# A change to a kernel

A Trainium2 kernel in raw Bass. Each change is traced through the code before it is run; then its result is given, and at the end why.

## The inputs

From the reference program:

~~~python
D_MODEL = 1024
BATCH = 1
SEQ = 512
DEPTH = 4
N_MIXERS = 3
EXPAND = 2
D_INNER = EXPAND * D_MODEL
POOL_WINDOWS = (2, 4, 8, 16)
N_POOL_GROUPS = len(POOL_WINDOWS)
POOL_GROUP = D_INNER // N_POOL_GROUPS
CONV_WIDTH = 3
N_HEADS = 16
QK_NOPE_DIM = 128
QK_ROPE_DIM = 64
V_HEAD_DIM = D_INNER // N_HEADS
Q_LORA_RANK = 384
KV_LORA_RANK = 256
MLA_IN_DIM = Q_LORA_RANK + KV_LORA_RANK + QK_ROPE_DIM + D_INNER
ATTN_SCALE = (QK_NOPE_DIM + QK_ROPE_DIM) ** -0.5
ROPE_BASE = 10000.0
Q_BLOCK = 128
NORM_EPS = 1e-6
MAX_POS_OFFSET = 1024
N_POOL = (DEPTH + 2) // 3
N_CONV = (DEPTH + 1) // 3
N_MLA = DEPTH // 3
DEPTH_2 = 2
CHUNK = 64
EPS = 1e-6
ROPE_THETA = 10000.0
SB_HEAD_DIM = 64
SB_WIDTH = D_MODEL // 2
SB_HEADS = SB_WIDTH // SB_HEAD_DIM
DF_HEAD_DIM = 64
DF_WIDTH = D_MODEL - SB_WIDTH
DF_HEADS = DF_WIDTH // (2 * DF_HEAD_DIM)
MIX_WIDTH = SB_WIDTH + DF_WIDTH
PROJ_WIDTH = 3 * SB_WIDTH + 3 * DF_WIDTH
D_FF = 4 * D_MODEL
_drawn_inputs = setup_inputs
def setup_inputs(seed=0):
    out = dict(first_inputs(seed))
    for name, value in second_inputs(seed + 1).items():
        if name != "x":
            out[name + "_2"] = value
    return out
def setup_inputs(seed=0):
    import zlib
    import numpy as np
    out = dict(_drawn_inputs(seed))
    spreads = {}
    factors = {'pool_scale': 3.173,
     'mla_norm': 8.0,
     'mla_q_norm': 8.0,
     'mla_kv_norm': 8.0,
     'attn_norm_2': 4.046,
     'subln_norm_2': 7.638,
     'lam_q2_2': 8.0,
     'mlp_norm_2': 3.677,
     'final_norm_2': 2.827}
    for name, (base, spread) in spreads.items():
        noise = np.random.default_rng([zlib.crc32(name.encode()), seed]).standard_normal(out[name].shape)
        drawn = base * np.exp(spread * noise) if base else spread * noise
        out[name] = __import__('jax').numpy.asarray(drawn.astype(out[name].dtype))
    for name, factor in factors.items():
        out[name] = (out[name] * factor).astype(out[name].dtype)
    return out
~~~

## The kernel

This version passes the check below. Parts that the changes do not touch are left out, as marked.

~~~python
import itertools
import math
from contextlib import ExitStack
import numpy as np
import concourse.bass as bass
from concourse import mybir
F32 = mybir.dt.float32
F32R = mybir.dt.float32r
I32 = mybir.dt.int32
ALU = mybir.AluOpType
ACT = mybir.ActivationFunctionType
AXX = mybir.AxisListType.X
S = 512
NT = 8
WN = 1024
NRAW = 4
NSPLIT = 3
# ... lines 18 to 38 left out
C_ID, C_ONE, C_CAUS, C_CHUNK, C_INV, C_CNT, C_SGN, C_EPS = (
# ... lines 40 to 53 left out
    ('wo', 0, 1), ('wo', 0, 2), ('wo', 0, 3), ('wo', 1, 0), ('wo', 1, 1), ('wo', 1, 2), ('wo', 1, 3))
LAYER_BANKS = (
    0, 1, 2, 3, 4, 0, 1, 2, 3, 1, 0, 4, 2, 3, 0, 1, 4, 2, 3, 0, 1, 2, 4, 3, 0, 0, 3, 4, 1, 2, 0, 1, 2, 3, 4, 0, 1,
# ... lines 57 to 62 stand in the diff
class Quiet:
    def said(self, *a, **k):
        return self
    matmul = transpose = activation = copy = preload_act_table_set = tensor_tensor = said
    scalar_tensor_tensor = tensor_scalar = tensor_copy = tensor_reduce = reciprocal = memset = said
    dma_start = wait_ge = then_inc = said
class Engine:
    def __init__(self, handle, sems):
        self.do = handle
        self.sems = sems
        self.past = {}
    def wait_ge(self, name, value):
        if value > self.past.get(name, 0):
            self.past[name] = value
            self.do.wait_ge(self.sems[name], value)
class Counts:
    def __init__(self, sems):
        self.sems = sems
        self.total = dict.fromkeys(SEMS, 0)
        self.value = {}
        self.known = None
    def mark(self, name, *results, by=1):
        self.total[name] += by
        for r in results:
            assert r not in self.value or r[0] in ("accfree", "wfree", "stored", "dup"), r
            self.value[r] = (name, self.total[name])
        return self.sems[name], by
    def at(self, *result):
        if self.known is None:
            return "act", 0
        return self.known[result]
def unit_table(D):
    units, index, lows = [], {}, False
    def add(key, src, ncol, dup=False):
        index[key] = len(units)
        units.append([src, ncol, dup])
    flips = []
    def low(on):
        flips.append((len(units), on))
# ... lines 102 to 115 left out
    for i2 in range(8):
        for i in (2 * i2, 2 * i2 + 1):
            for off, nm in ((16, "cc"), (32, "ch"), (0, "cb"), (48, "cz")):
# ... lines 119 to 172 left out
        for at, now in flips:
# ... lines 174 to 244 left out
def program(nc, D, out):
    ctx = ExitStack()
    with ctx:
# ... lines 248 to 252 left out
        YH = [sb(f"yh{i}", S, F32R) for i in range(8)]
        YL = [sb(f"yl{i}", S, F32R) for i in range(8)]
        G = [sb(f"g{i}", S, F32R) for i in range(20)]
        SETS = [[sb(f"s1{i}", 1280), sb(f"s2{i}", 1280), sb(f"pth{i}", 1280, F32R), sb(f"ptl{i}", 1280, F32R)]
                for i in range(2)]
        S1, S2, PTH, PTL = SETS[0]
        raw = [sb(f"raw{i}", WN) for i in range(NRAW)]
        WH = [sb(f"wh{i}", WN, F32R) for i in range(NSPLIT)]
        WL = [sb(f"wl{i}", WN, F32R) for i in range(NSPLIT)]
# ... lines 262 to 264 left out
        ACC = sb("acc", S)
# ... lines 266 to 269 left out
        onesr = sb("onesr", 128, F32R)
# ... lines 271 to 274 left out
        PS = [ctx.enter_context(nc.psum_tensor(f"ps{i}", [128, S], F32)) for i in range(8)]
# ... lines 276 to 278 left out
        def f(ap):
            return ap.bitcast(F32)
        ident = const[:, C_ID:C_ID + 128]
        ones = const[:, C_ONE:C_ONE + 128]
# ... lines 283 to 290 left out
        def temp(*key):
            n = temps[key][0]
            return TF[n][:, PAD:PAD + S]
        def shifted(key, d):
            return TF[temps[key][0]][:, PAD - d:PAD + S - d]
        place = {}
        def ps(*key):
            return PS[place.get(key, 0)]
        def dqk(h):
            return (((YH[4], YL[4]), (YH[5], YL[5])), ((YH[6], YL[6]), (YH[7], YL[7])),
# ... lines 301 to 307 stand in the diff
        QH, QLO, KVH, KVL, KRH, KRL = G[0:3], G[3:6], G[6:8], G[8:10], G[10], G[11]
        qh, ql, kh, kl = G[12:16]
        RQ = G[16:18]
        X1, X2 = SETS[1][0:2]
        QF = (X1[:, 0:S], X1[:, S:2 * S], X2[:, 0:S])
        Z3 = (S2[:, 0:S], S2[:, S:2 * S], X2[:, S:2 * S])
        KVF = (S1[:, 0:S], S1[:, S:2 * S])
        PROB = (S1, X1)
        CD, CR2 = X1[:, 0:S], X1[:, S:2 * S]
        POS, TURNS = X2[:, 0:S], X2[:, S:2 * S]
        vh, vl = SETS[1][2], SETS[1][3]
        PZ = (S1[:, 0:S], S1[:, S:2 * S], S2[:, 0:S], S2[:, S:2 * S])
        CV = (S1[:, 0:S], S1[:, S:2 * S])
        CB = (S2[:, 0:S], S2[:, S:2 * S])
        R1 = SETS[1][0][:, 0:S]
        XT = [(b[:, 0:S], b[:, S:2 * S]) for b in (SL, GA, GB)] + [(COS[:, :], SIN[:, :])]
# ... lines 324 to 329 stand in the diff
            return ("acc", use, {"kv": 1, "q": 2}.get(use, 7 if isinstance(use, int) else 0))
        NORMS = ("pool_norm0", "conv_norm", "mla_norm", "pool_norm1", "attn_norm0", "mlp_norm0", "attn_norm1",
                 "mlp_norm1")
        def pe_program(handle, c):
# ... lines 334 to 336 left out
            def use(i, key):
                if ring[1][i] is not None:
# ... lines 339 to 346 left out
            def unit_ready(n):
                pe.wait_ge(*at("wlo", n))
# ... lines 349 to 352 left out
                return pe.do.matmul(o, ll, rh_, start=False, stop=stop)
            def gemm8(key, h, l, ready=None, norm=None):
                n = unit[key]
# ... lines 356 to 362 stand in the diff
                    cc = slice(k * 128, k * 128 + 128)
                    mm = mm3(b[:, :], wh[:, cc], wl[:, cc], h[k][:, :], l[k][:, :], k == 0, k == 7)
                mm.then_inc(*mark("group", ("mm",) + key, ("wfree", n)))
            def xgemm(st, *key, first=False, norm=None):
                gemm8(key, XH, XL, (lambda k: ("xl", st, k)) if first else None, norm)
            def out_proj(name, rb, first=0):
                for m in range(first, 8):
# ... lines 370 to 375 stand in the diff
                    *mark("group", ("mm", "rs", use), ("accfree", use)))
            def row_squares(use, src=None):
                b = bank("rr", use)
                src = ACC if src is None else src
                for i in range(4):
                    mm = pe.do.matmul(b[:, i:i + 1], src[:, i * 128:i * 128 + 128], ones[:, 0:1], start=True, stop=True)
                mm.then_inc(*mark("group", ("mm", "rr", use), ("accfree", use)))
            def first_pair(st, keys, rows):
# ... lines 384 to 386 left out
                for k in rows:
                    pe.wait_ge(*at("xh", st, k))
                    cc = slice(k * 128, k * 128 + 128)
# ... lines 390 to 392 left out
                for key, n, (wh, wl), b in zip(keys, ns, ws, bs):
                    for k in rows:
                        pe.wait_ge(*at("xl", st, k))
                        cc = slice(k * 128, k * 128 + 128)
                        mm = pe.do.matmul(b[:, :], wh[:, cc], XL[k][:, :], start=False, stop=k == rows[-1])
                    mm.then_inc(*mark("group", ("mm",) + key, ("wfree", n)))
            def opening():
                keys = [("u", 0, 0, 0), ("u", 0, 0, 1)]
                bs = [bank(*key) for key in keys]
                def part(u, k, w, xs, start=False, stop=False):
                    cc = slice(k * 128, k * 128 + 128)
                    return pe.do.matmul(bs[u][:, :], w[:, cc], xs[k][:, :], start=start, stop=stop)
                for u, ks in ((0, (0, 1)), (1, (0, 1, 2))):
                    pe.wait_ge(*at("whi", u))
                    for k in ks:
                        pe.wait_ge(*at("xh", 0, k))
                        part(u, k, WH[u], XH, start=k == 0)
                        if u == 0:
                            pe.wait_ge(*at("wlo", u))
# ... lines 412 to 414 left out
                pe.wait_ge(*at("wlo", 1))
# ... lines 416 to 422 left out
                for k in range(8):
                    pe.wait_ge(*at("xl", 0, k))
                    for u in range(2):
                        mm = part(u, k, WH[u], XL, stop=k == 7)
                        if k == 7:
                            mm.then_inc(*mark("group", ("mm",) + keys[u], ("wfree", u)))
            def pool_layer(j, st):
                for g in range(4):
                    if j == 0 and g == 0:
# ... lines 432 to 438 stand in the diff
                        n = unit["grp", j, g, i2]
                        wh, wl = unit_ready(n)
                        for ii in range(2):
                            b = bank("grp", j, g, 2 * i2 + ii)
                            for k in range(4):
                                if i2 == 0 and ii == 0:
                                    pe.wait_ge(*at("gl", j, g, k))
                                cc = slice(k * 256 + ii * 128, k * 256 + ii * 128 + 128)
                                gh, gl = G[(g % 2) * 8 + k], G[(g % 2) * 8 + 4 + k]
                                mm = mm3(b[:, :], wh[:, cc], wl[:, cc], gh[:, :], gl[:, :], k == 0, k == 3)
                            mm.then_inc(*mark("group", ("mm", "grp", j, g, 2 * i2 + ii), ("wfree", n)))
                    if g % 2:
                        out_proj(f"po{j}", g // 2)
            def conv_layer():
# ... lines 453 to 461 stand in the diff
                        out_proj("co", i2 // 4)
            def turn_probs(src, key):
                for kbs, k0, n in TP:
# ... lines 465 to 471 left out
                    mm.then_inc(*mark("group", ("mm", "tp") + key + (kbs[0],)))
            def weigh_v(key, col, PH, PL, VH, VL):
                b = bank("pv", *key)
                for kb in range(4):
                    cc = slice(KOFF[kb], KOFF[kb] + 512 - 128 * kb)
                    mm = mm3(b[:, kb * 128:512], VH(kb, col), VL(kb, col), PH[:, cc], PL[:, cc], kb == 0, kb == 3)
                mm.then_inc(*mark("group", ("mm", "pv") + key))
            def mla_layer():
                def q_up(key, n, cols):
                    wh, wl = unit_ready(n)
                    b = bank(*key)
                    for k, c0 in enumerate(cols):
                        cc = slice(c0, c0 + 128)
                        mm = mm3(b[:, :], wh[:, cc], wl[:, cc], QH[k][:, :], QLO[k][:, :], k == 0, k == 2)
                    mm.then_inc(*mark("group", ("mm",) + key, ("wfree", n)))
                def k_up(h, n, c0):
                    wh, wl = unit_ready(n)
                    b = bank("kn", h)
                    for k in range(2):
                        cc = slice(c0 + k * 128, c0 + k * 128 + 128)
                        mm = mm3(b[:, :], wh[:, cc], wl[:, cc], KVH[k][:, :], KVL[k][:, :], k == 0, k == 1)
                    mm.then_inc(*mark("group", ("mm", "kn", h), ("wfree", n)))
# ... lines 494 to 500 left out
                def v_pair(h, halves=range(2)):
                    n = unit["vk", h]
                    wh, wl = unit_ready(n)
                    for half in halves:
# ... lines 505 to 511 left out
                        mm.then_inc(*mark("group", ("mm", "vv", h, half), ("wfree", n)))
                def nope(o, qb):
                    qc, n = slice(qb * 128, qb * 128 + 128), 128 * (qb + 1)
                    mm3(o, qh[:, qc], ql[:, qc], kh[:, 0:n], kl[:, 0:n], True, False)
                def rope(o, h, qb):
                    qc, n = slice(qb * 128, qb * 128 + 128), 128 * (qb + 1)
# ... lines 518 to 522 left out
                def scores(h):
# ... lines 524 to 531 left out
                    rope(b01[:, 128:384], h, 1).then_inc(*mark("group", ("mm", "sc", h, 16)))
                    rope(b2[:, 0:384], h, 2).then_inc(*mark("group", ("mm", "sc", h, 32)))
                    rope(b3[:, :], h, 3).then_inc(*mark("group", ("mm", "sc", h, 34)))
# ... lines 535 to 540 left out
                def out_part(m, ks):
# ... lines 542 to 548 left out
                    if ks[-1] == 7:
                        mm.then_inc(*mark("group", ("mm", "mo", 1, m), ("wfree", n)))
# ... lines 551 to 606 left out
            def second_layer(l):
                st = 4 + 2 * l
                def v_part(which, part, half):
                    n = unit["v", l, which, part, half]
                    wh, wl = unit_ready(n)
                    for tb in range(4):
# ... lines 613 to 615 left out
                        tc = slice(tb * 128, tb * 128 + 128)
                        for kk in range(4):
# ... lines 618 to 620 left out
                            cc = slice(kk * 256, kk * 256 + 256)
# ... lines 622 to 624 left out
                        if tb == 3:
                            done.append(("wfree", n))
                        if done:
                            mm.then_inc(*mark("group", *done))
                def norms():
                    ring[0] = home[4:8]
                    sum_squares(st)
                    row_squares(st)
                    if l == 0:
                        b = bank("rs", "ob")
                        pe.wait_ge(*at("obsq", 7))
                        pe.do.matmul(b[:, :], ones, OB[:, :], start=True, stop=True).then_inc(
                            *mark("group", ("mm", "rs", "ob")))
                        row_squares("ob", OB)
                    ring[0] = planned
                def proj(*key):
# ... lines 641 to 651 stand in the diff
                        for kb in kbs:
# ... lines 653 to 659 stand in the diff
                        if len(kbs) == 2:
                            o = b[:, 0:512].rearrange("p (a c) -> p a c", a=2)[:, :, 0:128]
                            cover = hidden[:, :].rearrange("p (a c) -> p a c", a=1).to_broadcast([128, 2, 128])
                        pe.do.matmul(o, identr[:, :], cover, start=False, stop=True).then_inc(
                            *mark("group", ("mm", "ss", l, h, kbs[0])))
                def sb_between(h):
                    for n, (kbs, k0, width) in enumerate(GR):
# ... lines 667 to 669 left out
                        for kb in reversed(kbs):
                            for jb in range(kb, 4):
                                lhs = trir if jb == kb else onesr
                                c0 = KOFF[kb] - k0
                                o = b[:, c0 + 128 * (jb - kb):c0 + 512 - 128 * kb]
                                cc = slice(KOFF[jb], KOFF[jb] + 512 - 128 * jb)
                                pe.do.matmul(o, lhs[:, :], SBH[:, cc], start=jb == kb, stop=False)
                                mm = pe.do.matmul(o, lhs[:, :], SBL[:, cc], start=False, stop=jb == 3)
                        mm.then_inc(*mark("group", ("mm", "sb", l, h, kbs[0])))
                def sb_pv(h):
# ... lines 680 to 683 left out
                    weigh_v((l, "s", h), slice(p * 128, p * 128 + 128), SBH, SBL,
                            lambda kb, col: VH[kb][:, col], lambda kb, col: VL[kb][:, col])
                def df_scores(h, base):
                    (q_h, q_l), (k_h, k_l) = dqk(h)
                    pe.wait_ge(*at("t1split", l, "dq", h))
                    pe.wait_ge(*at("t1split", l, "dk", h))
                    for qb in DF_QBS[base]:
                        qc, n = slice(qb * 128, qb * 128 + 128), 128 * (qb + 1)
                        c0 = 128 if qb == 1 else 0
                        b0, b1 = [ps("ds", l, h, 0, m) if qb == 1 else bank("ds", l, h, qb, m) for m in range(2)]
                        lo, hi = slice(0, 64), slice(64, 128)
# ... lines 695 to 700 left out
                    mm.then_inc(*mark("group", ("mm", "ds", l, h, base)))
# ... lines 702 to 712 left out
                def wo(half, m, parts=(0, 1, 2, 3)):
# ... lines 714 to 721 left out
                    if parts[-1] == 3:
                        mm.then_inc(*mark("group", ("mm", "wo", l, half, m), ("wfree", n)))
# ... lines 724 to 759 left out
            def turn_x(tb, half):
# ... lines 761 to 765 left out
                mm.then_inc(*mark("group", ("mm", "ox", tb, half)))
            def last_product():
                for half in range(2):
                    bs = [bank("ft", half, tb) for tb in range(4)]
                    for kps in ((0,), (1,), (2, 3)) if half else ((0,), (1,), (2,), (3,)):
# ... lines 771 to 775 left out
                        for i, tb in steps:
# ... lines 777 to 782 left out
                            if k == 7:
                                done = [("mm", "ft", half, tb)] + ([("wfree", n) for n in ns] if tb == 3 else [])
                                mm.then_inc(*mark("group", *done))
                        if kps[-1] < 3:
                            mm.then_inc(*mark("group", ("wfree", ns[0])))
# ... lines 788 to 800 left out
        def own_temp(e, at, *key):
            before = temps[key][1]
            if before is not None:
                e.wait_ge(*at("tfree", *before))
            return temp(*key)
        QUARTERS = ((0, 32), (32, 0), (64, 96), (96, 64))
        def act_program(handle, c):
# ... lines 808 to 810 left out
            def weights(n):
                while made[0] <= min(n, len(units) - 1):
                    k = made[0]
                    _, ncol, dup, _ = units[k]
                    act.wait_ge(*at("raw", k))
                    if k >= NSPLIT:
                        act.wait_ge(*at("wfree", k - NSPLIT))
                    r, h = raw[k % NRAW], WH[k % NSPLIT]
                    if dup:
# ... lines 820 to 822 left out
                        act.do.activation(hv[:, :, 1, :], rv, ACT.Copy).then_inc(*mark("whi", ("whi", k)))
                    else:
                        act.do.activation(h[:, 0:ncol], r[:, 0:ncol], ACT.Copy).then_inc(*mark("whi", ("whi", k)))
# ... lines 826 to 828 left out
            def high(dst, src, need, done, scale=None):
                act.wait_ge(*at(*need))
                if scale is None:
                    act.do.activation(dst, src, ACT.Copy).then_inc(*mark("act", done))
                else:
                    act.do.activation(dst, src, ACT.Copy, scale=scale).then_inc(*mark("act", done))
            def square(use, k, src, need):
                act.wait_ge(*at(*need))
                if k == 0:
                    if acc_before(use):
                        act.wait_ge(*at(*acc_before(use)))
                    act.do.activation(ACC[:, :], src, ACT.Square).then_inc(*mark("act", ("acc", use, 0)))
                else:
                    t = own_temp(act, at, "sq", use, k)
# ... lines 843 to 848 stand in the diff
                    act.do.activation(t, b[:, :], ACT.Ln, scale=1.0 / n).then_inc(
                        *mark("act", ("root", use), ("psfree", "rs", use)))
                else:
                    act.do.activation(t, b[:, :], ACT.Sqrt, bias=eps, scale=1.0 / n).then_inc(
                        *mark("act", ("root", use), ("psfree", "rs", use)))
                if log:
                    dst = own_temp(act, at, "rs", *use[1:])
                    act.wait_ge(*at("root", use))
                    act.do.activation(dst, t, ACT.Exp, scale=-0.5).then_inc(
                        *mark("act", ("rstd", use), ("tfree",) + rt_key(use)))
            def root_rows(use, col):
                b = ps("rr", use)
                act.wait_ge(*at("mm", "rr", use))
                act.do.activation(small[:, col + 4:col + 8], b[:, 0:4], ACT.Sqrt, bias=eps, scale=1.0 / 1024).then_inc(
                    *mark("act", ("rootr", use), ("psfree", "rr", use)))
            def x_high(st, m):
                high(XH[m][:, :], x[m][:, :], ("x", st, m), ("xh", st, m), vcol(NORMS[st], m))
# ... lines 866 to 917 left out
            def conv_layer(done):
                for i2 in range(8):
                    for i in (2 * i2, 2 * i2 + 1):
# ... lines 921 to 924 left out
                        act.wait_ge(*at("ch", i))
                        if i > 1:
                            act.wait_ge(*at("cb", i - 2))
                        act.do.activation(CV[i % 2], temp("ch", i), ACT.Copy, scale=vcol("conv_w2", i)).then_inc(
# ... lines 929 to 1078 left out
            def between(m):
# ... lines 1080 to 1089 left out
                high(XH[m][:, :], x[m][:, :], ("xf", m), ("xh", 4, m), vcol("attn_norm0", m))
            def second_layer(l, done):
                st = 4 + 2 * l
                def v_high(which, part):
                    for tb in range(4):
                        act.wait_ge(*at("rows", l))
                        high(VS[which][0][tb][:, part * 256:part * 256 + 256],
# ... lines 1097 to 1114 left out
                def plain(nm, p):
                    qs, _, ks = sqk(p)
                    t = temp("pj", l, nm, p)
                    if p > 1:
                        act.wait_ge(*at("mm", "ss", l, 3 if p == 2 else 5, 0))
                    if nm == "sk":
                        high(ks[0][0:64, :], t[0:64, :], ("pj", l, nm, p), ("plhx", l, p))
                        high(ks[1][64:128, :], t[64:128, :], ("pj", l, nm, p), ("plh", l, nm, p))
                        return
                    if p == 3:
                        act.wait_ge(*at("mm", "ds", l, 2, 16))
                    high(qs[1][:, :], t, ("pj", l, nm, p), ("plh", l, nm, p))
                    act.wait_ge(*at("plh", l, nm, p))
# ... lines 1128 to 1138 stand in the diff
                def rot(nm, h):
                    if h == 2:
                        act.wait_ge(*at("mm", "ss", l, 3, 0) if nm == "dq" else at("mm", "ds", l, 0, 16))
                    if h == 3:
                        act.wait_ge(*at("mm", "ds", l, 1, 16))
                    high(dqk(h)[0 if nm == "dq" else 1][0][:, :], temp("t1", l, nm, h), ("t1", l, nm, h),
                         ("t1h", l, nm, h))
                def soft(h):
                    if h:
                        act.wait_ge(*at("bpl", l, h - 1, 0))
                    for kbs, k0, n in GR:
                        act.wait_ge(*at("mm", "ss", l, h, kbs[0]))
                        act.do.activation(SA[:, k0:k0 + n], ps("ss", l, h, kbs[0])[:, 0:n], ACT.Abs).then_inc(
                            *mark("act", ("abs", l, h, kbs[0])))
                    for kbs, k0, n in GR:
                        act.wait_ge(*at("abs", l, h, kbs[0]))
                        act.do.activation(SA[:, k0:k0 + n], SA[:, k0:k0 + n], ACT.Exp, scale=-1.0).then_inc(
                            *mark("act", ("sexp", l, h, kbs[0])))
                    for kbs, k0, n in GR:
                        act.wait_ge(*at("sexp", l, h, kbs[0]))
                        act.do.activation(SA[:, k0:k0 + n], SA[:, k0:k0 + n], ACT.Ln, bias=1.0).then_inc(
                            *mark("act", ("soft", l, h, kbs[0])))
                def keep(h):
                    if h:
                        act.wait_ge(*at("mm", "pv", l, "s", h - 1))
                    for kbs, k0, n in GR:
                        high(SBH[:, k0:k0 + n], SA[:, k0:k0 + n], ("kept", l, h, kbs[0]), ("kph", l, h, kbs[0]))
                def weights_of(h):
                    act.wait_ge(*at("mm", "sb", l, h, 0))
                    for kbs, k0, n in GR:
                        act.wait_ge(*at("logw", l, h, kbs[0]))
                        act.do.activation(SA[:, k0:k0 + n], SA[:, k0:k0 + n], ACT.Exp).then_inc(
                            *mark("act", ("wexp", l, h, kbs[0])))
                        high(SBH[:, k0:k0 + n], SA[:, k0:k0 + n], ("wexp", l, h, kbs[0]), ("bph", l, h, kbs[0]))
                def sb_out(h):
                    p, e = h // 2, h % 2
                    rr = slice(64 * e, 64 * e + 64)
# ... lines 1176 to 1191 left out
                def df_turn(h):
                    turn_high(DFH, (l, h), None, ("mm", "pv", l, "d", h - 1) if h else None)
                def df_out(h):
                    if h:
                        act.wait_ge(*at("yl", "wo", l, 4 + h - 1))
                    else:
                        act.wait_ge(*at("mm", "rr", "ob") if l == 0 else at("yl", "wo", 0, 7))
# ... lines 1199 to 1204 left out
                def df_high(h):
                    if h in (1, 2):
                        act.wait_ge(*at("mm", "ds", l, h + 1, 16))
                    high(YH[4 + h][:, :], OB[:, :], ("on", l, h), ("yh", "wo", l, 4 + h))
# ... lines 1209 to 1215 left out
                v_high(0, 0)
                taking('sk', l, 0)
                plain("sq", 0)
                taking('v', l, 0, 1, 0)
                plain("sk", 0)
                taking('dq', l, 0)
                soft(0)
                double(0)
                keep(0)
                taking('v', l, 0, 1, 1)
                turned("dq", 0)
                v_high(0, 1)
                taking('dk', l, 0)
# ... lines 1229 to 1231 left out
                taking('sq', l, 1)
                rot("dk", 0)
                taking('dk', l, 1)
                plain("sq", 1)
                soft(1)
                df_exp(0, 34)
                keep(1)
                double(1)
                sb_out(0)
                turned("dk", 1)
                taking('sk', l, 1)
                taking('dk', l, 2)
                plain("sk", 1)
# ... lines 1245 to 1390 left out
        def dve_program(handle, c):
# ... lines 1392 to 1396 left out
            def weights(n):
                while made[0] <= min(n, len(units) - 1):
                    k = made[0]
                    made[0] += 1
                    _, ncol, dup, on_pool = units[k]
                    if on_pool:
                        continue
                    dve.wait_ge(*at("whi", k))
                    r, h, lo = raw[k % NRAW], WH[k % NSPLIT], WL[k % NSPLIT]
                    if dup:
                        hv = h[:, 0:2 * ncol].rearrange("p (k d c) -> p k d c", d=2, c=64)
                        lv = lo[:, 0:2 * ncol].rearrange("p (k d c) -> p k d c", d=2, c=64)
                        rv = r[:, 0:ncol].rearrange("p (k c) -> p k c", c=64)
                        dve.do.tensor_tensor(lv[:, :, 0, :], rv, f(hv[:, :, 0, :]), ALU.subtract)
                        dve.do.tensor_tensor(lv[:, :, 1, :], rv, f(hv[:, :, 1, :]), ALU.subtract).then_inc(
                            *mark("wlo", ("wlo", k)))
                    else:
                        dve.do.tensor_tensor(lo[:, 0:ncol], r[:, 0:ncol], f(h[:, 0:ncol]), ALU.subtract).then_inc(
                            *mark("wlo", ("wlo", k)))
            def taking(*key):
                weights(unit[key] + LOOK)
            def low(dst, src, h, need, *done):
                dve.wait_ge(*at(*need))
                dve.do.tensor_tensor(dst, src, f(h), ALU.subtract).then_inc(*mark("dve", *done))
            def low_scaled(dst, src, h, scale, need, *done):
# ... lines 1422 to 1427 stand in the diff
            def recip_rows(use, *done):
                dve.wait_ge(*at("rootr", use))
                dve.do.reciprocal(small[:, 0:4], small[:, 4:8]).then_inc(*mark("dve", *done))
# ... lines 1431 to 1441 left out
            def out_proj(name, rb, st=None, first=0):
                for m in range(first, 8):
                    taking(name, rb, m)
                    add_out(m, (name, rb, m), ("x", name, rb, m) if st is None else ("x", st, m))
                    if st is not None and st != "mid" and st < 8:
# ... lines 1447 to 1519 left out
            def conv_layer():
                for i2 in range(8):
                    for i in (2 * i2, 2 * i2 + 1):
# ... lines 1523 to 1533 left out
                        dve.wait_ge(*at("mm", "ch", i))
                        dve.wait_ge(*at("psfree", "cc", i))
                        dve.do.tensor_tensor(t, ps("ch", i)[:, :], CD, ALU.mult).then_inc(
# ... lines 1537 to 1539 left out
                        dve.do.scalar_tensor_tensor(a, shifted(("ch", i), 1), vcol("conv_w1", i), a, ALU.mult,
                                                    ALU.add).then_inc(*mark("dve"))
                        dve.wait_ge(*mine())
                        dve.do.scalar_tensor_tensor(a, shifted(("ch", i), 2), vcol("conv_w0", i), a, ALU.mult,
                                                    ALU.add).then_inc(*mark("dve", ("cv0", i), ("tfree", "ch", i)))
# ... lines 1545 to 1754 left out
            def second_layer(l):
# ... lines 1756 to 1770 left out
                def norms():
# ... lines 1772 to 1778 left out
                    for n, o, r, key in ((0, t, R1, ("rs", "ob")), (1, small[:, 4:8], small[:, 0:4], ("rr", "ob"))):
                        dve.wait_ge(*at("mm", *key))
                        dve.wait_ge(*mine())
                        dve.do.tensor_tensor(o, ps(*key)[:, 0:4 if n else S], r, ALU.mult).then_inc(
# ... lines 1783 to 1785 left out
                def both_norms():
# ... lines 1787 to 1789 left out
                    for n, o, r, dst, done in (
                            (0, t, R1, R[:, :], (("rstdr",), ("tfree", "both"))),
# ... lines 1792 to 1800 left out
                def v_low(which, part):
                    for tb in range(4):
                        cc = slice(part * 256, part * 256 + 256)
# ... lines 1804 to 1808 left out
                def project(nm, k):
                    t = own_temp(dve, at, "pj", l, nm, k)
                    dve.wait_ge(*at("rstdr")) if l == 0 else dve.wait_ge(*at("rstd", st))
                    if nm == "sq":
                        dve.wait_ge(*at("mm", nm, l, k))
                        dve.do.scalar_tensor_tensor(t, ps(nm, l, k)[:, :], 0.125, R[:, :], ALU.mult, ALU.mult).then_inc(
                            *mark("dve", ("psfree", nm, l, k), ("pj", l, nm, k)))
                    else:
                        scaled(t, st, (nm, l, k), ("pj", l, nm, k))
                def plain(nm, k):
                    qs, q_l, ks = sqk(k)
                    t = temp("pj", l, nm, k)
                    if nm == "sk":
                        low(ks[0][64:128, :], t[0:64, :], ks[0][0:64, :], ("plhx", l, k), ("plx", l, k))
# ... lines 1823 to 1829 stand in the diff
                def rot(nm, h):
                    dh, dl = dqk(h)[0 if nm == "dq" else 1]
                    low(dl[:, :], temp("t1", l, nm, h), dh[:, :], ("t1h", l, nm, h), ("t1split", l, nm, h),
                        ("tfree", "t1", l, nm, h))
                def soft(h):
                    for kbs, k0, n in GR:
                        a = SA[:, k0:k0 + n]
                        src = ps("ss", l, h, kbs[0])[:, 0:n]
                        dve.wait_ge(*at("soft", l, h, kbs[0]))
                        dve.do.scalar_tensor_tensor(SL[:, k0:k0 + n], src, 0.0, a, ALU.min, ALU.subtract).then_inc(
# ... lines 1840 to 1843 left out
                def keep(h):
                    for kbs, k0, n in GR:
                        low(SBL[:, k0:k0 + n], SA[:, k0:k0 + n], SBH[:, k0:k0 + n], ("kph", l, h, kbs[0]),
                            ("kpl", l, h, kbs[0]))
                def between(h):
                    for kbs, k0, n in GR:
                        dve.wait_ge(*at("mm", "sb", l, h, kbs[0]))
                        dve.do.tensor_tensor(SA[:, k0:k0 + n], SL[:, k0:k0 + n], ps("sb", l, h, kbs[0])[:, 0:n],
                                             ALU.subtract).then_inc(
                            *mark("dve", ("logw", l, h, kbs[0]), ("psfree", "sb", l, h, kbs[0])))
                def weights_of(h):
                    for kbs, k0, n in GR:
                        low(SBL[:, k0:k0 + n], SA[:, k0:k0 + n], SBH[:, k0:k0 + n], ("bph", l, h, kbs[0]),
                            ("bpl", l, h, kbs[0]))
                def sb_out(h):
                    p, e = h // 2, h % 2
                    rr = slice(64 * e, 64 * e + 64)
                    low(YL[p][rr, :], ps("pv", l, "s", h)[rr, :], YH[p][rr, :], ("yh", "wo", l, p, e),
# ... lines 1862 to 1906 left out
                def df_norm(h):
                    dve.wait_ge(*at("rstd", ("df", l, h)))
                    dve.wait_ge(*at("lamgs", l))
                    dve.do.scalar_tensor_tensor(OB[:, :], OB[:, :], GS, temp("rs", l, h), ALU.mult, ALU.mult).then_inc(
# ... lines 1911 to 2113 left out
        def pool_program(handle, c):
# ... lines 2115 to 2119 left out
            def weights(n):
                while made[0] <= min(n, len(units) - 1):
                    k = made[0]
                    made[0] += 1
                    _, ncol, dup, on_pool = units[k]
                    if not on_pool:
                        continue
                    pool.wait_ge(*at("whi", k))
                    r, h, lo = raw[k % NRAW], WH[k % NSPLIT], WL[k % NSPLIT]
# ... lines 2129 to 2135 left out
                    else:
                        pool.do.tensor_tensor(lo[:, 0:ncol], r[:, 0:ncol], f(h[:, 0:ncol]), ALU.subtract).then_inc(
# ... lines 2138 to 2140 left out
            def add_square(use, k):
                pool.wait_ge(*at("sqt", use, k))
                pool.wait_ge(*at("acc", use, k - 1))
                pool.do.tensor_tensor(ACC[:, :], ACC[:, :], temp("sq", use, k), ALU.add).then_inc(
# ... lines 2145 to 2330 left out
        def sp_program(handle, c):
# ... lines 2332 to 2334 left out
            def weights(n):
                while made[0] <= min(n, len(units) - 1):
                    k = made[0]
                    made[0] += 1
                    src, ncol, _, _ = units[k]
                    if k >= NRAW:
                        sp.wait_ge(*at("wlo", k - NRAW))
                    sp.do.dma_start(raw[k % NRAW][:, 0:ncol], src).then_inc(
                        *mark(f"raw{k % NRAW}", ("raw", k), by=16))
            sp.do.dma_start(vec[:, :], D["vec"]).then_inc(*mark("vec", ("vec",), by=16))
            for m in range(8):
                sp.do.dma_start(x[m][:, :], D["x"][m]).then_inc(*mark(f"xin{m}", ("xin", m), by=16))
                if m < 2:
                    weights(m)
            sp.do.dma_start(const[:, :], D["const"]).then_inc(*mark("consts", by=16))
            weights(2)
            sp.do.dma_start(OB[:, 0:256], D["strict"]).then_inc(*mark("consts", ("const",), by=16))
            weights(unit["cc", 0])
            sp.do.dma_start(POS.bitcast(I32), D["pos"]).then_inc(*mark("pos", ("pos",), by=16))
            for l in range(2):
                weights(unit["v", l, 0, 0, 0] + LOOK - 1)
                if temps["lam", l][1]:
                    sp.wait_ge(*at("tfree", *temps["lam", l][1]))
                sp.do.dma_start(temp("lam", l)[:, 0:256], D["lam"][l]).then_inc(*mark("lam", ("lam", l), by=16))
# ... lines 2359 to 2361 left out
                sp.do.dma_start(COS[:, :], D["cos2"]).then_inc(*mark("cos", ("cos2", l), by=16))
                for key in turned:
                    sp.wait_ge(*at("t1", *key))
                sp.do.dma_start(SIN[:, :], D["sin2"]).then_inc(*mark("sin", ("sin2", l), by=16))
            weights(unit["f2t", 0, 0] + LOOK)
            sp.wait_ge(*at("bpl", 1, 7, 0))
            sp.do.dma_start(S1[:, 0:1024], D["fn2"]).then_inc(*mark("fn", ("fn",), by=16))
            weights(len(units))
            for tb in range(4):
                for half in range(2):
                    sp.wait_ge(*at("o", tb, half))
                    sp.do.dma_start(out[0, tb * 128:tb * 128 + 128, half * S:half * S + S],
                                    x[2 * tb + half][:, :]).then_inc(*mark("out", ("stored",), by=16))
            sp.wait_ge(*at("stored"))
# ... lines 2376 to 2383 left out
        def _(e):
            sp_program(e, counts)
        @block.gpsimd
        def _(e):
            pool_program(e, counts)
        @block.scalar
        def _(e):
            act_program(e, counts)
        @block.vector
        def _(e):
            dve_program(e, counts)
        @block.tensor
        def _(e):
# ... lines 2397 to 2506 left out
~~~

## The check

Each version is built for the chip and then run in the instruction-level simulator with its race detector on. The run must end, and the outputs must be finite and agree with the reference within bounds. A version can fail by a data race, a semaphore race, a deadlock, NaN or inf, wrong values, a read of memory that it has not written, or a refusal by the build. The simulator fills memory that was never written with NaN and refuses most reads of bytes that still belong to an earlier tile. The race detector takes semaphore waits and drains, with what follows from them, as order. Queue order serves between TensorE's matmuls and transposes, except in the row-tile case below; on another engine it does not order a compute instruction's write after an earlier compute instruction's read, whatever the distance. It also counts as data races, when nothing orders them, two engines on one PSUM bank and 32-partition quadrant, reads included; two matmuls from different row tiles of one tiling mode into one bank and quadrant; and two Pool instructions in which different Q7 cores both read or both write the same 16 partitions, the cores being counted from each operand's start partition. A wait on an engine's compute instruction covers its earlier compute instructions. Most reads of SBUF or PSUM bytes last written under another tensor's name are refused, padding included.

## Change 1, to the kernel above

~~~diff
--- before.py
+++ after.py
@@ -57,6 +57,8 @@
     2, 3, 4, 1, 0, 2, 3, 4, 1, 1, 3, 4, 0, 2, 1, 3, 0, 4, 2, 3, 1, 4, 1, 2, 3, 0, 4, 1, 2, 4, 0, 3, 1, 2, 4, 0, 3,
     2, 1, 0, 2, 3, 4, 1, 0, 0, 2, 3, 4, 5, 6, 7, 1, 3, 7, 2, 4)
 LAST_BANKS = (0, 6, 5, 1, 3, 7, 2, 4)
+SUMS_SPLIT = (1, 2, 3, 5, 7)
+NORM_AT = 5
 LAST_ROWS = (1, 0, 4, 2, 3, 5, 7, 6)
 SEMS = ("xin0", "xin1", "xin2", "xin3", "xin4", "xin5", "xin6", "xin7", "consts", "vec", "raw0", "raw1", "raw2", "raw3", "pos", "lam", "cos", "sin", "fn", "out",
         "group", "dupa", "dupb", "whi", "wlo", "wlop", "act", "dve", "pool")
@@ -301,7 +303,7 @@
                     ((YH[3], YL[3]), (YH[5], YL[5])), ((YH[6], YL[6]), (YH[7], YL[7])))[h]
         def sqk(p):
             q0, ql_, k0, k1 = (YH[2], YL[2], YH[3], YL[3]) if p == 1 else G[8:12]
-            return (q0, (YL[1], YH[1], YH[2], YH[3])[p]), ql_, (k0, k1)
+            return (q0, YH[p]), (ql_, YL[p]), (k0, k1)
         VS = ((G[0:4], G[4:8]), (G[12:16], G[16:20]))
         SA, SL, SBH, SBL = SETS[0]
         GA, GB, DFH, DFL = SETS[1]
@@ -324,6 +326,8 @@
         LAM, GS = small[:, 60:61], small[:, 61:62]
         def linit(l):
             return 0.8 - 0.6 * math.exp(-0.3 * l)
+        def sum_parts(use):
+            return (PTH[:, 0:S], PTL[:, 0:S]) if use == 2 else (DFH[:, 0:S], DFL[:, 0:S])
         def last_square(use):
             if isinstance(use, tuple):
                 return ("accd", *use[1:])
@@ -356,7 +360,7 @@
                 wh, wl = unit_ready(n)
                 b = bank(*key)
                 for k in range(8):
-                    if norm is not None and k == 2:
+                    if norm is not None and k == (NORM_AT if norm in SUMS_SPLIT else 4):
                         sum_squares(norm)
                     if ready is not None:
                         pe.wait_ge(*at(*ready(k)))
@@ -370,6 +374,14 @@
                     gemm8((name, rb, m), YH, YL, (lambda k: ("yl", name, rb, k)) if m == first else None)
             def sum_squares(use):
                 b = bank("rs", use)
+                if use in SUMS_SPLIT:
+                    pe.wait_ge(*at("ones"))
+                    pe.wait_ge(*at("suml", use))
+                    h, lo = sum_parts(use)
+                    pe.do.matmul(b[:, :], onesr[:, :], h, start=True, stop=False)
+                    pe.do.matmul(b[:, :], onesr[:, :], lo, start=False, stop=True).then_inc(
+                        *mark("group", ("mm", "rs", use)))
+                    return
                 pe.wait_ge(*at(*last_square(use)))
                 pe.wait_ge(*at("const"))
                 pe.do.matmul(b[:, :], ones, ACC[:, :], start=True, stop=True).then_inc(
@@ -432,7 +444,7 @@
                         opening()
                     for i in range(2 if j == 0 and g == 0 else 0, 4):
                         xgemm(st, "u", j, g, i, first=g == 0 and i == 0,
-                              norm=st if g == 0 and i == (1 if j else 3) else None)
+                              norm=st if g == 0 and i == 3 else None)
                     for i in range(4):
                         xgemm(st, "z", j, g, i)
                     for i2 in range(2):
@@ -453,9 +465,7 @@
                 for i2 in range(8):
                     for i in (2 * i2, 2 * i2 + 1):
                         xgemm(1, "cc", i, first=i == 0)
-                        if i == 0:
-                            sum_squares(1)
-                        xgemm(1, "ch", i)
+                        xgemm(1, "ch", i, norm=1 if i == 0 else None)
                         xgemm(1, "cb", i)
                         xgemm(1, "cz", i)
                     if i2 % 4 == 3:
@@ -641,11 +651,10 @@
                     xgemm(st, key[0], l, key[1])
                 def sb_scores(h):
                     p, e = h // 2, h % 2
-                    qs, q_l, ks = sqk(p)
-                    rr = slice(64 * e, 64 * e + 64)
+                    qs, qls, ks = sqk(p)
                     pe.wait_ge(*at("pl", l, "sq", p))
                     pe.wait_ge(*at("plx", l, p) if e == 0 else at("pl", l, "sk", p))
-                    pe.wait_ge(*at("dup", l, p, e))
+                    pe.wait_ge(*at("dup", l, p, 1))
                     pe.wait_ge(*at("ones"))
                     for n, (kbs, k0, width) in enumerate(GR):
                         b = use(sb_banks[n], ("ss", l, h, kbs[0]))
@@ -653,7 +662,7 @@
                             o = b[:, KOFF[kb] - k0:KOFF[kb] - k0 + 512 - 128 * kb]
                             kc, qc = slice(kb * 128, kb * 128 + 128), slice(kb * 128, 512)
                             pe.do.matmul(o, ks[e][:, kc], qs[e][:, qc], start=kb == kbs[0], stop=False)
-                            pe.do.matmul(o, ks[e][rr, kc], q_l[rr, qc], start=False, stop=False)
+                            pe.do.matmul(o, ks[e][:, kc], qls[e][:, qc], start=False, stop=False)
                     for kbs, k0, width in GR:
                         b = ps("ss", l, h, kbs[0])
                         o, cover = b[:, 0:128], hidden[:, :]
@@ -843,6 +852,8 @@
                     act.do.activation(t, src, ACT.Square).then_inc(*mark("act", ("sqt", use, k)))
             def root(use, n, log=False):
                 b = ps("rs", use)
+                if use in SUMS_SPLIT:
+                    high(sum_parts(use)[0], ACC[:, :], last_square(use), ("sumh", use))
                 t = own_temp(act, at, *rt_key(use))
                 act.wait_ge(*at("mm", "rs", use))
                 if log:
@@ -1128,11 +1139,16 @@
                     for rr in (slice(0, 64), slice(64, 128)):
                         act.do.dma_start(f(qs[0][rr, :]), f(qs[1][0:64, :])).then_inc(*mark("dupa", ("dup", l, p, 0), by=16))
                 def double(p):
-                    q = sqk(p)[0][1]
+                    (_, q), (low0, low1), _ = sqk(p)
+                    act.wait_ge(*at("pl", l, "sq", p))
+                    for rr in (slice(0, 64), slice(64, 128)):
+                        act.do.dma_start(f(low1[rr, :]), f(low0[64:128, :])).then_inc(
+                            *mark("dupa", ("dup", l, p, 0), by=16))
                     act.wait_ge(*at("dup", l, p, 0))
-                    act.wait_ge(*at("pl", l, "sq", p))
                     if l or p:
                         act.wait_ge(*at("dup", l, p - 1, 1) if p else at("dup", l - 1, 3, 1))
+                    act.do.dma_start(f(low0[64:128, :]), f(low0[0:64, :])).then_inc(
+                        *mark("dupb", ("dup", l, p, 1), by=16))
                     act.do.dma_start(f(q[0:64, :]), f(q[64:128, :])).then_inc(*mark("dupb", ("dup", l, p, 1), by=16))
                 def turned(nm, h):
                     swap(l, nm, h, ps(nm, l, h), ("mm", nm, l, h))
@@ -1422,6 +1438,9 @@
                 dve.wait_ge(*at(*need))
                 dve.do.scalar_tensor_tensor(dst, src, scale, f(h), ALU.mult, ALU.subtract).then_inc(*mark("dve", *done))
             def recip_root(use, dst):
+                if use in SUMS_SPLIT:
+                    h, lo = sum_parts(use)
+                    low(lo, ACC[:, :], h, ("sumh", use), ("suml", use), ("accfree", use))
                 dve.wait_ge(*at("root", use))
                 dve.do.reciprocal(dst, temp(*rt_key(use))).then_inc(
                     *mark("dve", ("rstd", use), ("tfree",) + rt_key(use)))
@@ -1823,7 +1842,7 @@
                         low(ks[1][0:64, :], t[64:128, :], ks[1][64:128, :], ("plh", l, nm, k), ("pl", l, nm, k),
                             ("tfree", "pj", l, nm, k))
                     else:
-                        low(q_l[:, :], t, qs[1][:, :], ("plh", l, nm, k), ("pl", l, nm, k), ("tfree", "pj", l, nm, k))
+                        low(q_l[0][:, :], t, qs[1][:, :], ("plh", l, nm, k), ("pl", l, nm, k), ("tfree", "pj", l, nm, k))
                 def turned(nm, h):
                     turn_cos((l, nm, h), ps(nm, l, h)[:, :], (("cosr", l), ("mm", nm, l, h), ("sw", l, nm, h)),
                              ("psfree", nm, l, h))
~~~

### Trace

1. The hunks, in order.
- Constants `SUMS_SPLIT = (1, 2, 3, 5, 7)` and `NORM_AT = 5`.
- `sqk`: the second high query buffer becomes `YH[p]` (new only for p = 0); the low part becomes the pair `(ql_, YL[p])`.
- `sum_parts`: `PTH`/`PTL` for use 2, else `DFH`/`DFL`, columns 0:512.
- `gemm8`: `sum_squares` moves from k = 2 to k = 5 (split uses) or k = 4; bank `rs`.
- `sum_squares`: two float32r matmuls with `onesr`, gated on `ones` and `suml`; marks `mm rs` on `group`, no `accfree`.
- `pool_layer`: the norm sits at i = 3 for both j.
- `conv_layer`: the norm moves inside the gemm `ch` 0.
- `sb_scores`: gated on `("dup", l, p, 1)` for both e; `rr` removed.
- The second score matmul uses 128 partitions of `ks[e]` and `qls[e]`.
- ACT `root`: writes the high part of `ACC`, marks `sumh`.
- ACT `double`: two more DMAs on `dupa`, one more on `dupb`.
- DVE `recip_root`: writes the low part, marks `suml` and `accfree`.
- DVE `plain`: the destination is `q_l[0]`.

2. Build checks. `mark` asserts unique results except `accfree`, `wfree`, `stored`, `dup`. `sumh` and `suml` are marked once per call of `root` and `recip_root`; the repeated `("dup", l, p, 0)` and `("dup", l, p, 1)` fall under the exception, and `self.value[r]` keeps the last total. `onesr` is [128, 128] F32R and `PTH`, `PTL`, `DFH`, `DFL` are F32R; the output is one bank of 512 fp32. The new DMAs have `f(...)` on both sides, so they are SBUF to SBUF copies without a cast, legal from ACT, each `by=16`. No tensor is added.

3. The split sum for use 1. Is the chain free of a cycle? ACT `high(sum_parts(use)[0], ACC, last_square(use), ("sumh", use))` needs `("acc", 1, 7)`. DVE `low(lo, ACC, h, ("sumh", use), ...)` follows it and marks `suml`. PE at k = 5 of `ch` 0 needs `suml`, then marks `mm rs`. ACT's `act.wait_ge(*at("mm", "rs", use))` stands after its `high`, and DVE's `dve.wait_ge(*at("root", use))` stands after its `low`. The chain runs acc, sumh, suml, mm rs, root, rstd, each mark issued before its engine blocks. The places where `root`, `recip_root` and the writer of `ones` are called are left out.

4. Release of `ACC`. The split path returns before the PE mark of `accfree`. DVE's `low` marks it, and it started only after `sumh`, so both the ACT read and the DVE read are finished when `square` with k = 0 passes `acc_before(use)`. The body of `acc_before` is left out.

5. Overwrite of `DFH`/`DFL`. These are `SETS[1][2:4]`, also named `vh`, `vl`; use 2 avoids them by taking `PTH`/`PTL`. For uses 3, 5 and 7 the earlier readers include PE matmuls (`weigh_v`). `last_square` follows the squares of `x`, which follow the output projection's `group` marks, and the Trainium skill, "TensorE: Matmul & The Clock Gate", states that matmuls start and end in program order. That orders the overwrite after those reads. Columns 0:512 are written whole by `high` and `low` before PE reads them.

6. Bank order. In the conv layer the requests change from cc, rs, ch to cc, ch, rs: the same three ring entries, with `rs` opened in another bank while `ch` 0 accumulates. In pool layer 1 they change from u0, u1, rs, u2, u3 to u0, u1, u2, u3, rs. `use` blocks on the previous holder of a ring entry. The printed lines show no fault here.

7. `YH[0]` as `qs[1]` for p = 0. ACT writes it in `plain("sq", 0)` after `("pj", l, "sq", 0)`, which follows `mm sq` and so all earlier PE reads of `YH[0]`. Does `sb_out(0)` overwrite it before head 1 reads it? In the ACT list `soft(1)` blocks on `("mm", "ss", l, 1, ...)` and stands before `sb_out(0)`. DVE's `sb_out` writes `YL[0]` after the `yh` mark. Both writes come after the scores of head 1.

8. Counts for l = 0, p = 0. `plain("sq", 0)` issues two DMAs, `dupa` total 32. `double(0)` adds two, total 64, so `("dup", 0, 0, 0)` is now (`dupa`, 64). Its two `dupb` DMAs make `("dup", 0, 0, 1)` equal (`dupb`, 32). Both are full counts of all DMAs in flight on that semaphore, and `act.wait_ge(*at("dup", l, p, 0))` stands before `low0[64:128]` is overwritten. Inside `double` the order holds.

9. Who increments `dupb`, and when? Only the last two DMAs of `double(p)`. The ACT list, which no hunk touches, reads `plain("sq", 0)`, `taking('v', l, 0, 1, 0)`, `plain("sk", 0)`, `taking('dq', l, 0)`, `soft(0)`, `double(0)`. In the passing version head 0 (e = 0) needed `("dup", l, 0, 0)`, made inside `plain("sq", 0)`, ahead of `soft(0)`; only head 1 needed `dupb`.

10. The changed version, run by hand for l = 0, h = 0.
- PE enters `sb_scores(0)`: `pl sq` and `plx` are met, then `pe.wait_ge(*at("dup", l, p, 1))` asks `dupb` >= 32. `dupb` is 0.
- ACT enters `soft(0)`: h = 0 skips `bpl`, then `act.wait_ge(*at("mm", "ss", l, h, kbs[0]))` asks `group` for the count marked by the last matmuls of `sb_scores(0)`.
- Those matmuls lie behind PE's blocked `wait_ge`; no other engine marks `group`.
- The `dma_start` calls of `double(0)` lie behind ACT's blocked `wait_ge` in ACT's stream, and no other engine marks `dupb`.
PE needs `dupb` 32 from ACT, ACT needs the `ss` mark from PE. The cycle does not depend on timing. The same shape would recur at p = 1 only if `soft(2)` preceded `double(1)`; the list shows `double(1)` earlier, but that point is never reached.

11. Remaining places. With the DMAs done, e = 0 would compute `ks[0]` = [k high; k low] against [q low; q low], adding only the small low-by-low term, so the values would stay right. `YL[2]` and `YL[3]` as `low1` are covered by the `ss 3`, `ss 5` and `ds 2` conditions in `plain`, which precede `double` through `pl sq`. At the stall the two `dupa` DMAs of `plain` finish with nobody blocked on them.

12. Weighing. Steps 3 to 7 show no fault on the printed lines; the unseen ring order or call sites there concern blocking conditions and would also end in a stall. The cycle of step 10 between `soft(0)` and `sb_scores(0)` holds on every schedule, at the first stick-breaking head of layer l = 0. The forecast is a deadlock there.

Verdict before the run: it deadlocks (chance of passing: 2 in 100).

### Result

The version deadlocked.

~~~text
DeadlockException: Deadlock detected!
simulate(): machine quiescent with 24 timeline(s) still parked — deadlock:
  core 0 I-1469: parked on SemWait { wait: SyncWait { sync_type: semaphore, id: 123, ant_name: Some("s_whi"), wait_mode: sem_ge_imm, wait_value: Some(271), wait_reg: None }, receive_overhead_ns: 35 }
  core 0 I-17724: parked on SemWait { wait: SyncWait { sync_type: semaphore, id: 122, ant_name: Some("s_dupb"), wait_mode: sem_ge_imm, wait_value: Some(32), wait_reg: None }, receive_overhead_ns: 12 }
  core 0 I-3590: parked on SemWait { wait: SyncWait { sync_type: semaphore, id: 120, ant_name: Some("s_group"), wait_mode: sem_ge_imm, wait_value: Some(431), wait_reg: None }, receive_overhead_ns: 8 }
[cut]
~~~

## Why change 1 failed

Another version passed the same check. Against the failing version (the hunks that bear on the fault; 4 others are left out):

~~~diff
--- before.py
+++ after.py
@@ -652,9 +652,8 @@
                 def sb_scores(h):
                     p, e = h // 2, h % 2
                     qs, qls, ks = sqk(p)
-                    pe.wait_ge(*at("pl", l, "sq", p))
                     pe.wait_ge(*at("plx", l, p) if e == 0 else at("pl", l, "sk", p))
-                    pe.wait_ge(*at("dup", l, p, 1))
+                    pe.wait_ge(*at("dup", l, p))
                     pe.wait_ge(*at("ones"))
                     for n, (kbs, k0, width) in enumerate(GR):
                         b = use(sb_banks[n], ("ss", l, h, kbs[0]))
@@ -1134,22 +1133,20 @@
                         return
                     if p == 3:
                         act.wait_ge(*at("mm", "ds", l, 2, 16))
-                    high(qs[1][:, :], t, ("pj", l, nm, p), ("plh", l, nm, p))
+                    if l or p:
+                        act.wait_ge(*at("dup", l, p - 1) if p else at("dup", l - 1, 3))
+                    high(qs[0][0:64, :], t[0:64, :], ("pj", l, nm, p), ("plhq", l, p))
+                    high(qs[1][64:128, :], t[64:128, :], ("pj", l, nm, p), ("plh", l, nm, p))
+                    act.wait_ge(*at("plhq", l, p))
+                    act.do.dma_start(f(qs[0][64:128, :]), f(qs[0][0:64, :])).then_inc(*mark("dup", by=16))
                     act.wait_ge(*at("plh", l, nm, p))
-                    for rr in (slice(0, 64), slice(64, 128)):
-                        act.do.dma_start(f(qs[0][rr, :]), f(qs[1][0:64, :])).then_inc(*mark("dupa", ("dup", l, p, 0), by=16))
+                    act.do.dma_start(f(qs[1][0:64, :]), f(qs[1][64:128, :])).then_inc(*mark("dup", by=16))
                 def double(p):
-                    (_, q), (low0, low1), _ = sqk(p)
+                    _, (low0, low1), _ = sqk(p)
+                    act.wait_ge(*at("plq", l, p))
+                    act.do.dma_start(f(low0[64:128, :]), f(low0[0:64, :])).then_inc(*mark("dup", by=16))
                     act.wait_ge(*at("pl", l, "sq", p))
-                    for rr in (slice(0, 64), slice(64, 128)):
-                        act.do.dma_start(f(low1[rr, :]), f(low0[64:128, :])).then_inc(
-                            *mark("dupa", ("dup", l, p, 0), by=16))
-                    act.wait_ge(*at("dup", l, p, 0))
-                    if l or p:
-                        act.wait_ge(*at("dup", l, p - 1, 1) if p else at("dup", l - 1, 3, 1))
-                    act.do.dma_start(f(low0[64:128, :]), f(low0[0:64, :])).then_inc(
-                        *mark("dupb", ("dup", l, p, 1), by=16))
-                    act.do.dma_start(f(q[0:64, :]), f(q[64:128, :])).then_inc(*mark("dupb", ("dup", l, p, 1), by=16))
+                    act.do.dma_start(f(low1[0:64, :]), f(low1[64:128, :])).then_inc(*mark("dup", ("dup", l, p), by=16))
                 def turned(nm, h):
                     swap(l, nm, h, ps(nm, l, h), ("mm", nm, l, h))
                 def rot(nm, h):
@@ -1235,8 +1232,8 @@
                 taking('v', l, 0, 1, 0)
                 plain("sk", 0)
                 taking('dq', l, 0)
+                double(0)
                 soft(0)
-                double(0)
                 keep(0)
                 taking('v', l, 0, 1, 1)
                 turned("dq", 0)
~~~

The rule comes from the code: an engine issues nothing that stands behind its own blocked `wait_ge`. The change makes `sb_scores` wait on `("dup", l, p, 1)` for both heads of a pair. For l = 0, p = 0 that is `dupb` >= 32, two DMAs of 16, both issued by ACT at the end of `double(0)`. The ACT list keeps `soft(0)` ahead of `double(0)`, and `soft(0)` opens with `act.wait_ge(*at("mm", "ss", l, h, kbs[0]))`, a `group` count that PE marks at the end of `sb_scores(0)`. Each waits for the other.

The message shows I-17724 parked on `s_dupb` 32, the PE wait. I-3590 on `s_group` 431 is likely ACT in `soft(0)`, and I-1469 on `s_whi` 271 is likely a `weights` call starved by the stalled ACT.

The same ACT order was safe before the change, because head 0 waited on `("dup", l, p, e)` with e = 0, marked in `plain("sq", 0)` ahead of `soft(0)`.

The passing version issues `double(0)` before `soft(0)`. PE now waits on `("dup", l, p)`, 64 from four DMAs for l = 0, p = 0, all issued ahead of ACT's wait in `soft(0)`, which cures the cycle. A chip would hang too (not run): the Trainium skill, "Debugging Trainium Hangs", lists unsatisfiable semaphore waits as a cause.

The trace in hindsight. The forecast was right. Steps 9 and 10 decided it: `dupb` rises only in `double(p)`, and `soft(0)` blocks ahead of `double(0)`. Step 8's counts hold: `dupa` 2 × 16 = 32, then 64; `dupb` 32, the value in the message.



Steps 3, 4 and 6 rested on left-out call sites, `acc_before` and bank order. Step 5 guessed the earlier readers of `DFH`/`DFL` and skipped use 1. The run got past the first network's split sums and reached `dupb` 32 without an earlier stall. The printed hunks of the passing version do not touch the split sums or the moved norms, but four hunks are left out, so the print does not settle those doubts for uses 5 and 7. Step 11's version of `double` was not run to its end. The trace named no second fault.

To carry over. When a change points a consumer's `wait_ge` at a result marked later in the producer's program, find where that mark is issued in the producer's call list and check every wait ahead of it for a dependence on the consumer's own later marks, beginning with the first trip.
